# A change to a kernel

A Trainium2 kernel in Tile. Each change is traced through the code before it is run; then its result is given, and at the end why.

## The inputs

From the reference program:

~~~python
D_MODEL = 1024
BATCH = 1
SEQ = 2048
DEPTH = 1
CTX_LEN = 256
GRID_W = 64
MIX_WIDTH = 2 * D_MODEL
CONV_WIDTH = MIX_WIDTH // 2
SSM_WIDTH = MIX_WIDTH - CONV_WIDTH
CONV_TAPS = 31
CONV_PAD = CONV_TAPS // 2
SSM_GROUP = 16
SSM_GROUPS = SSM_WIDTH // SSM_GROUP
SSM_STATE = 64
DT_MIN = 1e-3
DT_MAX = 1e-1
EPS = 1e-6
IN_COLS = 3 * CONV_WIDTH + 2 * SSM_WIDTH
SPLITS = (CONV_WIDTH, 2 * CONV_WIDTH, 3 * CONV_WIDTH, 3 * CONV_WIDTH + SSM_WIDTH)
U_START = 3 * CONV_WIDTH
kernel_name = 'hybrid_conformer_s5_prefix_dit_layer'
_first_inputs = setup_inputs
_narrow_inputs = setup_inputs
~~~

The reference program's inputs, by name, type and shape:

~~~text
x: float32 [1, 2048, 1024]
c: float32 [1, 1024]
ctx: float32 [1, 256, 1024]
c_ctx: float32 [1024]
norm_g: float32 [1, 1024]
w_ada: float32 [1, 1024, 3072]
b_ada: float32 [1, 3072]
w_in: float32 [1, 1024, 5120]
conv_dw: float32 [1, 31, 1024]
conv_db: float32 [1, 1024]
conv_ln_g: float32 [1, 1024]
conv_ln_b: float32 [1, 1024]
ssm_a_re: float32 [1, 2, 64, 64]
ssm_a_im: float32 [1, 2, 64, 64]
ssm_log_dt: float32 [1, 2, 64]
ssm_b_re: float32 [1, 2, 64, 64, 16]
ssm_b_im: float32 [1, 2, 64, 64, 16]
ssm_c_re: float32 [1, 2, 64, 16, 64]
ssm_c_im: float32 [1, 2, 64, 16, 64]
ssm_d: float32 [1, 1024]
ssm_glu_w: float32 [1, 1024, 1024]
ssm_glu_b: float32 [1, 1024]
w_out: float32 [1, 2048, 1024]
final_g: float32 [1024]
~~~

## The kernel

This version passes the check below. Parts that the changes do not touch are left out, as marked.

~~~python
import math
from contextlib import ExitStack
import concourse.bass as bass
import concourse.tile as tile
from concourse import mybir
F32 = mybir.dt.float32
F32R = mybir.dt.float32r
I32 = mybir.dt.int32
AF = mybir.ActivationFunctionType
ALU = mybir.AluOpType
MUL, ADD, SUB = ALU.mult, ALU.add, ALU.subtract
P = 128
D = 1024
SEQ = 2048
CTX = 256
T = 8
NC_ = SEQ // T
NX = CTX // T
NCOL = NC_ + NX
KT = D // P
NB = SEQ // 512
GR = 64
GH = 16
TAPS = 31
PAD = TAPS // 2
GRIDW = 64
ROWS = SEQ // GRIDW
EPS = 1e-6
TOE_PRIO = -600
MAGIC = 12582912.0
TWO_PI = 2.0 * math.pi
S_C, S_NG, S_BA, S_DW, S_DB, S_LG, S_LB, S_GB, S_D = 0, 16, 24, 48, 296, 304, 312, 320, 328
S_W = 344
C_ID, C_INV, C_POS, C_MASK, C_HPI, C_32, C_MAG = 0, 128, 256, 544, 560, 561, 562
C_W = 564
def _rsqrt(nc, pool, v, n, tag):
    it = pool.tile([P, n], I32, tag=f"{tag}i", name=f"{tag}i")
    y = pool.tile([P, n], I32, tag=f"{tag}y", name=f"{tag}y")
    p = pool.tile([P, n], F32, tag=f"{tag}p", name=f"{tag}p")
    nc.vector.tensor_scalar(it, v.bitcast(I32), 1, None, op0=ALU.logical_shift_right)
    nc.vector.tensor_scalar(y, it, -1.0, 1597463007.0, op0=MUL, op1=ADD)
    yf = y.bitcast(F32)
    for _ in range(3):
        nc.vector.scalar_tensor_tensor(p, yf, -0.5, yf, op0=MUL, op1=MUL)
        nc.vector.tensor_tensor(p, p, v, op=MUL)
        nc.vector.scalar_tensor_tensor(yf, p, 1.5, yf, op0=ADD, op1=MUL)
    return yf
class K:
    pass
def build(ctx: ExitStack, tc: tile.TileContext, ins: dict, out: bass.AP):
    nc = tc.nc
    DR = bass.MemoryType.DRAM
    PS = bass.MemoryType.PSUM
    const = ctx.enter_context(tc.tile_pool(name="const", bufs=1))
    dram = ctx.enter_context(tc.tile_pool(name="dram", bufs=1, space=DR))
    wp = ctx.enter_context(tc.tile_pool(name="wp", bufs=2))
    stage = ctx.enter_context(tc.tile_pool(name="stage", bufs=3))
    mm = ctx.enter_context(tc.tile_pool(name="mm", bufs=3, space=PS))
    u_d = [dram.tile([P, SEQ], F32, name=f"u_d{i}") for i in range(KT)]
    uc_d = [dram.tile([P, CTX], F32, name=f"uc_d{i}") for i in range(KT)]
    y_d = [dram.tile([P, SEQ], F32, name=f"y_d{i}") for i in range(KT)]
    sg_d = [dram.tile([P, SEQ], F32, name=f"sg_d{i}") for i in range(KT)]
    cg_d = [dram.tile([P, SEQ], F32, name=f"cg_d{i}") for i in range(KT)]
    cv_d = [dram.tile([P, SEQ], F32, name=f"cv_d{i}") for i in range(KT)]
    toe_d = [dram.tile([P, 240], F32, name=f"toe_d{i}") for i in range(GR // 4)]
    f_d = [dram.tile([P, 2, 4, P], F32, name=f"f_d{i}") for i in range(GR // 4)]
    gate_d = dram.tile([1, D], F32, name="gate_d")
    mix_d = [dram.tile([4, P, 16, P], F32, name=f"mix_d{i}") for i in range(NB)]
    cst = const.tile([P, C_W], F32, name="cst")
    nc.sync.dma_start(cst, ins["consts"])
    sml = const.tile([P, S_W], F32, name="sml")
    nc.sync.dma_start(sml, ins["smalls"])
    ident = cst[:, C_ID:C_ID + P]
    inv = cst[:, C_INV:C_INV + P]
    pos = cst[:, C_POS:C_POS + NCOL]
    mask = cst[:, C_MASK:C_MASK + GH]
    hpi = cst[:, C_HPI:C_HPI + 1]
    lre = const.tile([P, GR, T], F32, name="lre")
    lim = const.tile([P, GR, T], F32, name="lim")
    mag8 = const.tile([P, GR], F32, name="mag8")
    frq = const.tile([P, GR], F32, name="frq")
    frh = const.tile([P, GR], F32, name="frh")
    frl = const.tile([P, GR], F32, name="frl")
    kbr = const.tile([P, GR], F32, name="kbr")
    kbi = const.tile([P, GR], F32, name="kbi")
    ada = const.tile([P, 16, 2], F32, name="ada")
    ga = const.tile([P, KT, 2], F32, name="ga")
    vt, st = nc.vector.tensor_tensor, nc.vector.scalar_tensor_tensor
    vs = nc.vector.tensor_scalar
    act = nc.scalar.activation
    pt = nc.gpsimd.tensor_tensor
    last = [None]
    def mm3(ps, wh, wl, rh, rl, first, end):
        i = nc.tensor.matmul(ps, wh, rh, start=first, stop=False)
        if first and last[0] is not None:
            tc.add_manual_dep(i.ins, last[0].ins.name, mybir.DependencyInfo(
                mybir.DependencyClass.NoSync, mybir.DependencyReason.DATA), reason="order")
        nc.tensor.matmul(ps, wh, rl, start=False, stop=False)
        last[0] = nc.tensor.matmul(ps, wl, rh, start=False, stop=end)
    hh, xraw = {}, {}
    vstack, tstack, xstack, hstack, pstack = (ExitStack() for _ in range(5))
    vp = vstack.enter_context(tc.tile_pool(name="vp", bufs=2))
    tp = tstack.enter_context(tc.tile_pool(name="toe", bufs=1))
    xbp = xstack.enter_context(tc.tile_pool(name="xb", bufs=8))
    hpool = {}
    for nb in (0, 1):
        hpool[nb] = hstack.enter_context(tc.tile_pool(name=f"h{nb}", bufs=1, side="right"))
    nps = pstack.enter_context(tc.tile_pool(name="nps", bufs=1, space=PS))
    order = [None]
    def inorder(i):
        if order[0] is not None:
            tc.add_manual_dep(i.ins, order[0].ins.name, mybir.DependencyInfo(
                mybir.DependencyClass.NoSync, mybir.DependencyReason.DATA), reason="order")
        order[0] = i
    def load_x(pool, nb):
        for k in range(KT):
            xt = pool.tile([P, 512], F32, tag="x", name="xt")
            inorder(nc.sync.dma_start(xt, ins["x_t"][k * P:(k + 1) * P, nb * 512:(nb + 1) * 512]))
            xraw[k, nb] = xt
    def rms(tag, xts, n):
        nt = n // P
        ss = nps.tile([P, n], F32, tag="ss", name="ss")
        for k in range(KT):
            sq = stage.tile([P, n], F32, tag="sa", name="sq")
            act(sq, xts[k], AF.Square)
            q = k % 4
            nc.tensor.matmul(ss[32 * q:32 * q + 32], inv[:, 0:32], sq, start=(k < 4), stop=(k >= 4),
                             skip_group_check=True)
        sc = stage.tile([P, n], F32, tag="sa", name="ssc")
        act(sc, ss, AF.Copy)
        tm = nps.tile([P, nt], F32, tag="misc", name="sst")
        for i in range(nt):
            nc.tensor.matmul(tm[:, i:i + 1], sc[:, i * P:(i + 1) * P], cst[:, C_32:C_32 + 1], start=True, stop=True)
        v = const.tile([P, nt], F32, tag="nv" + tag, name="nv")
        vs(v, tm, EPS, None, op0=ADD)
        rs = _rsqrt(nc, const, v, nt, "nr" + tag)
        rb = nps.tile([P, n], F32, tag="rb", name="rb")
        for i in range(nt):
            dg = stage.tile([P, P], F32, tag="sa", name="dg")
            vs(dg, ident, rs[:, i:i + 1], float(D), op0=MUL, op1=MUL)
            nc.tensor.matmul(rb[:, i * P:(i + 1) * P], inv, dg, start=True, stop=True)
        return rb
    def modulate(xts, rb, n, which, part_of):
        for k in range(KT):
            hi, lo = part_of(k)
            sh_ = ada[:, k, which:which + 1]
            st(xts[k], xts[k], ga[:, k, which:which + 1], rb, op0=MUL, op1=MUL)
            act(hi, xts[k], AF.Identity, bias=sh_)
            st(lo, xts[k], sh_, hi.bitcast(F32), op0=ADD, op1=SUB)
    def xs_of(nb):
        return [xraw[k, nb] for k in range(KT)]
    def part_of(nb):
        def f(k):
            hh[k, nb] = (hpool[nb].tile([P, 512], F32R, tag=f"hi{k}", name="hi"),
                         hpool[nb].tile([P, 512], F32R, tag=f"lo{k}", name="lo"))
            return hh[k, nb]
        return f
    def weights(src, pool=wp, tag=""):
        raw = wp.tile([P, KT, P], F32, tag="wraw", bufs=1, name="wraw")
        nc.sync.dma_start(raw, src)
        return split(raw, pool, tag)
    def split(raw, pool=wp, tag=""):
        hi = pool.tile([P, KT, P], F32R, tag=f"whi{tag}", name="whi")
        lo = pool.tile([P, KT, P], F32R, tag=f"wlo{tag}", name="wlo")
        act(hi, raw, AF.Copy)
        pt(lo, raw, hi.bitcast(F32), op=SUB)
        return hi, lo
    def project(w, rhs, nb):
        ps = mm.tile([P, 512], F32, tag="mm", name="ps")
        for k in range(KT):
            rh, rl = rhs[k, nb]
            mm3(ps, w[0][:, k], w[1][:, k], rh, rl, k == 0, k == KT - 1)
        return ps
    def w_in(ct):
        return weights(ins["w_in"][ct])
    late = K()
    def conv(ct):
        v = vp.tile([P, SEQ], F32, tag="v", name="v")
        row = ct < KT // 2
        if row:
            vq = v.rearrange("p (e c a) -> p a e c", e=2, a=T // 2)
            half = [v.rearrange("p (e r m) -> p e r m", e=2, m=GRIDW // 2)[:, e] for e in range(2)]
        else:
            vq = v.rearrange("p (c a e) -> p a e c", e=2, a=T // 2)
            half = [v.rearrange("p (m e w) -> p e m w", e=2, w=GRIDW)[:, e] for e in range(2)]
        w, w2 = w_in(8 + ct), w_in(ct)
        for nb in range(NB):
            ps = project(w, hh, nb)
            act(vq[:, nb], ps.rearrange("p (j c) -> p j c", j=2), AF.Sigmoid)
            ps = project(w2, hh, nb)
            vt(vq[:, nb], ps.rearrange("p (j c) -> p j c", j=2), vq[:, nb], op=MUL)
            yield
        kw = sml[:, S_DW + TAPS * ct:S_DW + TAPS * (ct + 1)]
        M = GRIDW // 2 if row else ROWS // 2
        shp = [P, ROWS, M] if row else [P, M, GRIDW]
        q_shp = [P, ROWS, M + 1] if row else [P, M + 1, GRIDW]
        def at(t_, lo, hi):
            return t_[:, :, lo:hi] if row else t_[:, lo:hi, :]
        S_ = late.fir.tile(shp, F32, tag="S", name="fS")
        p_ = late.fir.tile(shp, F32, tag="P", name="fP")
        q_ = late.fir.tile(q_shp, F32, tag="Q", name="fQ")
        r_ = late.fir.tile(shp, F32, tag="R", name="fR")
        vt(S_, half[0], half[1], op=ADD)
        tap = (lambda j: kw[:, 2 * j + 15:2 * j + 16], lambda j: kw[:, 2 * j + 14:2 * j + 15],
               lambda j: comb[:, ct, j + 7:j + 8])
        nc.gpsimd.memset(at(q_, 0, 1), 0.0)
        for n, (acc, src, js, o) in enumerate(((p_, half[0], range(-7, 8), 0), (q_, half[1], range(-7, 9), 1),
                                               (r_, S_, range(-7, 9), 0))):
            if n == 1:
                act(at(acc, 1, M + 1), src, AF.Copy, scale=tap[n](0))
            else:
                act(acc, src, AF.Identity, scale=tap[n](0), bias=db[:, n // 2, ct:ct + 1])
            for j in sorted(js, key=abs)[1:]:
                lo_, hi_ = max(-o, -j), min(M, M - j)
                st(at(acc, lo_ + o, hi_ + o), at(src, lo_ + j, hi_ + j), tap[n](j), at(acc, lo_ + o, hi_ + o),
                   op0=MUL, op1=ADD)
        if row:
            y = [v.rearrange("p (a e r b) -> p e r b a", a=T // 2, e=2, r=ROWS)[:, e] for e in range(2)]
            tk = [t_.rearrange("p r (b a) -> p r b a", a=T // 2) for t_ in (p_, r_)]
            qk = [q_[:, :, i:i + M].rearrange("p r (b a) -> p r b a", a=T // 2) for i in range(2)]
        else:
            y = [v.rearrange("p (j m e b) -> p e m b j", j=T, m=M, e=2)[:, e] for e in range(2)]
            tk = [t_.rearrange("p m (b j) -> p m b j", j=T) for t_ in (p_, r_)]
            qk = [q_[:, i:i + M, :].rearrange("p m (b j) -> p m b j", j=T) for i in range(2)]
        vt(y[0], tk[0], qk[0], op=ADD)
        vt(p_, p_, at(q_, 1, M + 1), op=ADD)
        vt(y[1], tk[1], tk[0], op=SUB)
        nc.sync.dma_start(cv_d[ct], v)
        yield
    def scan_in(ct):
        w = w_in(24 + ct)
        for nb in range(NB):
            ps = project(w, hh, nb)
            us = stage.tile([P, 512], F32, tag="sa", name="us")
            act(us.rearrange("p (j c) -> p j c", j=2)[:, ::-1], ps.rearrange("p (j c) -> p j c", j=2), AF.Copy)
            nc.sync.dma_start(u_d[ct][:, (NB - 1 - nb) * 512:(NB - nb) * 512], us)
    def scan_in_ctx(ct, w):
        ps = mm.tile([P, CTX], F32, tag="mm", name="psc")
        for k in range(KT):
            mm3(ps, w[0][:, k], w[1][:, k], late.hch[:, k], late.hcl[:, k], k == 0, k == KT - 1)
        us = stage.tile([P, CTX], F32, tag="sa", name="usc")
        act(us.rearrange("p (j c) -> p j c", j=T)[:, ::-1], ps.rearrange("p (j c) -> p j c", j=T), AF.Copy)
        nc.sync.dma_start(uc_d[ct], us)
    gates = [(16 + ct, cg_d[ct]) for ct in range(KT)] + [(32 + ct, sg_d[ct]) for ct in range(KT)]
    def gate_tile(w, dst, nbs):
        for nb in nbs:
            ps = project(w, hh, nb)
            gs = stage.tile([P, 512], F32, tag="sa", name="gs")
            act(gs, ps, AF.Silu)
            nc.sync.dma_start(dst[:, nb * 512:(nb + 1) * 512], gs)
    with tc.tile_pool(name="wa", bufs=5, side="right") as wap, \
            tc.tile_pool(name="st", bufs=1, side="right") as sp, \
            tc.tile_pool(name="xa", bufs=16, side="right") as xap:
        are = sp.tile([P, GR], F32, name="are")
        aim = sp.tile([P, GR], F32, name="aim")
        ldt = sp.tile([P, GR], F32, name="ldt")
# ... lines 257 to 261 left out
        for i in range(4):
            cr = xbp.tile([P, 2, CTX], F32, tag="x", name="cr")
# ... lines 264 to 266 left out
        for k in range(KT):
            for h in range(2):
                wa = wap.tile([P, 1024], F32, tag="wa", name="wa")
# ... lines 270 to 273 left out
        for ct in range(KT):
            wa = wap.tile([P, KT, P], F32, tag="wa", name="wuc")
# ... lines 276 to 281 left out
        sil = sp.tile([P, KT, 32], F32, name="sil")
# ... lines 283 to 285 left out
        def sm(dt=F32, tag=None):
            cnt[0] += 1
            return sp.tile([P, GR], dt, tag=tag or f"sm{cnt[0]}", name=f"sm{cnt[0]}")
# ... lines 289 to 307 left out
        st(dt_, q, 1.0, s1, op0=ADD, op1=MUL)
        vt(dt_, dt_, s2, op=MUL)
        xr, phi = sm(), sm()
        vt(xr, are, dt_, op=MUL)
        vt(phi, aim, dt_, op=MUL)
        q, s1, s2 = exp_parts(xr)
        mag, em1 = sm(), sm()
        st(mag, q, 1.0, s1, op0=ADD, op1=MUL)
        vt(mag, mag, s2, op=MUL)
        vt(em1, q, s1, op=MUL)
        vt(em1, em1, s2, op=MUL)
        t0 = sm()
        vt(t0, s1, s2, op=MUL)
        vs(t0, t0, 1.0, None, op0=SUB)
        vt(em1, em1, t0, op=ADD)
        vt(t0, mag, mag, op=MUL)
        vt(t0, t0, t0, op=MUL)
        vt(mag8, t0, t0, op=MUL)
        n, ra, r = sm(), sm(), sm()
        vs(n, phi, 1.0 / TWO_PI, MAGIC, op0=MUL, op1=ADD)
        vs(n, n, MAGIC, None, op0=SUB)
# ... lines 329 to 341 left out
        vt(lr1, em1, cs, op=MUL)
        vt(sh, sh, sh, op=MUL)
        st(lr1, sh, -2.0, lr1, op0=MUL, op1=ADD)
        vs(lr, lr1, 1.0, None, op0=ADD)
        vt(li, mag, sn, op=MUL)
        f8, rh = sm(), sm()
        IH = 1.2734375
        IL = T / TWO_PI - IH
        vs(rh, ra, MAGIC / 512.0, MAGIC / 512.0, op0=ADD, op1=SUB)
        vt(ra, ra, rh, op=SUB)
        vs(f8, rh, IH, None, op0=MUL)
        vs(t0, f8, MAGIC, MAGIC, op0=ADD, op1=SUB)
        vt(f8, f8, t0, op=SUB)
        vs(t0, rh, IL, None, op0=MUL)
        st(t0, ra, IH + IL, t0, op0=MUL, op1=ADD)
        st(t0, n, -C3 * T / TWO_PI, t0, op0=MUL, op1=ADD)
        vt(f8, f8, t0, op=ADD)
        vs(t0, f8, MAGIC, MAGIC, op0=ADD, op1=SUB)
        vt(f8, f8, t0, op=SUB)
        nc.vector.tensor_copy(frq, f8)
        vs(frh, f8, 768.0, 768.0, op0=ADD, op1=SUB)
        vt(frl, f8, frh, op=SUB)
# ... lines 364 to 368 left out
        br = tp.tile([P, GR], F32, name="br")
        bi = tp.tile([P, GR], F32, name="bi")
        vt(den, are, are, op=MUL)
        vt(t0, aim, aim, op=MUL)
        vt(den, den, t0, op=ADD)
        nc.vector.reciprocal(den, den)
        vt(br, lr1, are, op=MUL)
        vt(t0, li, aim, op=MUL)
        vt(br, br, t0, op=ADD)
        vt(br, br, den, op=MUL)
        vt(bi, li, are, op=MUL)
        vt(t0, lr1, aim, op=MUL)
        vt(bi, bi, t0, op=SUB)
        vt(bi, bi, den, op=MUL)
        kr, ki = sm(), sm()
        vt(kr, lr, c8, op=MUL)
        vt(t0, li, s8, op=MUL)
        vt(kr, kr, t0, op=ADD)
        vt(ki, li, c8, op=MUL)
        vt(t0, lr, s8, op=MUL)
        vt(ki, ki, t0, op=SUB)
        vt(kbr, kr, br, op=MUL)
        vt(t0, ki, bi, op=MUL)
        vt(kbr, kbr, t0, op=SUB)
        vt(kbi, kr, bi, op=MUL)
        vt(t0, ki, br, op=MUL)
        vt(kbi, kbi, t0, op=ADD)
        pw = [tp.tile([P, GR, T], F32, tag="ff", bufs=2, name="pw") for i in range(2)]
        tw = sp.tile([P, GR, 4], F32, name="tw")
# ... lines 398 to 419 left out
        db = const.tile([P, 2, KT], F32, name="db")
        comb = const.tile([P, KT, 16], F32, name="comb")
# ... lines 422 to 427 left out
        adps = nps.tile([P, 512], F32, tag="misc", name="adps")
# ... lines 429 to 435 left out
        adc = stage.tile([P, 512], F32, tag="sa", name="adc")
        act(adc, adps, AF.Copy)
        adt = nps.tile([P, 4, P], F32, tag="misc", name="adt")
# ... lines 439 to 446 left out
        late.hch = vp.tile([P, KT, CTX], F32R, tag="v", name="hch")
        late.hcl = vp.tile([P, KT, CTX], F32R, tag="v", name="hcl")
        modulate(cxs, rbc, CTX, 1, lambda k: (late.hch[:, k], late.hcl[:, k]))
        rb0 = rms("x", xs_of(0), 512)
        def ctx_in(cts):
            for ct in cts:
                scan_in_ctx(ct, split(uws[ct]))
# ... lines 454 to 461 left out
    hpool[2] = hstack.enter_context(tc.tile_pool(name="h2", bufs=1, side="right", reuse_waits="tile"))
    hpool[3] = hstack.enter_context(tc.tile_pool(name="h3", bufs=1, side="right", reuse_waits="tile"))
# ... lines 464 to 470 left out
    tps = tstack.enter_context(tc.tile_pool(name="tps", bufs=1, space=PS))
    with tc.high_priority(offset=TOE_PRIO):
        tlast = [None]
        for b4 in range(GR // 4):
            g0 = 4 * b4
            bc = tp.tile([P, 4, 4, GH], F32, tag="bc", bufs=2, name="bc")
            for i, nm in enumerate(("b_re", "b_im", "c_re", "c_im")):
                nc.sync.dma_start(bc[:, i], ins[nm][:, g0:g0 + 4, :])
            bb = tp.tile([P, 2, 5, GH], F32, tag="bb", name="bb")
            tb = tp.tile([P, 4, GH], F32, tag="tb", name="tb")
            bbr, bbn = bb[:, 0], bb[:, 1]
            nc.gpsimd.memset(bb[:, :, 4], 0.0)
            a = br[:, g0:g0 + 4].unsqueeze(2).to_broadcast([P, 4, GH])
            b = bi[:, g0:g0 + 4].unsqueeze(2).to_broadcast([P, 4, GH])
            vt(bbr[:, 0:4], bc[:, 0], a, op=MUL)
            vt(tb, bc[:, 1], b, op=MUL)
            vt(bbr[:, 0:4], bbr[:, 0:4], tb, op=SUB)
            vt(bbn[:, 0:4], bc[:, 0], b, op=MUL)
            vt(tb, bc[:, 1], a, op=MUL)
            st(bbn[:, 0:4], bbn[:, 0:4], -1.0, tb, op0=MUL, op1=SUB)
            tz = [tps.tile([P, P], F32, tag=f"tz{d}", name=f"tz{d}") for d in range(2)]
            fs = []
            for h in range(2):
                ff = tp.tile([P, 2, 2, T, GH], F32, tag="ff", bufs=2, name="ff")
                shp = [P, 2, T, GH]
                g_ = slice(g0 + 2 * h, g0 + 2 * h + 2)
                cr, ci = (bc[:, i, 2 * h:2 * h + 2].unsqueeze(2).to_broadcast(shp) for i in (2, 3))
                lr_, li_ = (l[:, g_].unsqueeze(3).to_broadcast(shp) for l in (lre, lim))
                for i, (p, q, op) in enumerate(((lr_, li_, SUB), (li_, lr_, ADD))):
                    pp = tp.tile(shp, F32, tag="pp", bufs=3, name="pp")
                    pt(ff[:, i], cr, p, op=MUL)
                    pt(pp, ci, q, op=MUL)
                    vt(ff[:, i], ff[:, i], pp, op=op)
                nc.sync.dma_start(f_d[b4][:, :, 2 * h:2 * h + 2], ff.rearrange("p i g j h -> p i g (j h)"))
                fs.append(ff)
            for i, w in enumerate((bbr, bbn)):
                for q4 in range(4):
                    for d in range(2):
                        sl = slice(64 * d, 64 * d + 64)
                        m = nc.tensor.matmul(tz[d][32 * q4:32 * q4 + 32],
                                             w[sl, q4:q4 + 2, :].rearrange("p g h -> p (g h)"),
                                             fs[q4 // 2][sl, i, q4 % 2].rearrange("p j h -> p (j h)"),
                                             start=(i == 0), stop=(i == 1), skip_group_check=True)
                        if tlast[0] is not None:
                            tc.add_manual_dep(m.ins, tlast[0].ins.name, mybir.DependencyInfo(
                                mybir.DependencyClass.NoSync, mybir.DependencyReason.DATA), reason="order")
                        tlast[0] = m
            tzs = tp.tile([P, 240], F32, tag="tzs", name="tzs")
            act(tzs[:, 0:128], tz[1], AF.Copy)
            act(tzs[:, 128:240], tz[0][:, 16:128], AF.Copy)
            vt(tzs[:, 112:128], tzs[:, 112:128], tz[0][:, 0:16], op=ADD)
            st(tzs[:, 112:128], mask, sml[:, S_D + b4:S_D + b4 + 1], tzs[:, 112:128], op0=MUL, op1=ADD)
            nc.sync.dma_start(toe_d[b4], tzs)
    with tstack, tc.tile_pool(name="fir", bufs=1, reuse_waits="tile") as late.fir, \
            tc.tile_pool(name="gps", bufs=1, space=PS) as gpp:
        next(c0)
        silg = const.tile([P, KT], F32, name="silg")
        act(silg, sml[:, S_C:S_C + 16:2], AF.Silu)
        gps = gpp.tile([P, 512], F32, name="gps")
        def gate_rows(k):
            for c in range(2):
                wg = stage.tile([P, 512], F32, tag="sa", name="wag")
                nc.sync.dma_start(wg, ins["w_ada"][k * P:(k + 1) * P, 2048 + c * 512:2560 + c * 512])
                nc.tensor.matmul(gps[32 * c:32 * c + 1], silg[:, k:k + 1], wg,
                                 start=(k == 0), stop=(k == KT - 1), skip_group_check=True)
        u = 0
        for i in range(1, KT):
            for _ in conv(i):
                pass
            if i in (1, 2, 4, 6):
                gate_rows(u)
                scan_in(u)
                u += 1
        for i in range(u, KT):
            gate_rows(i)
            scan_in(i)
        for c in range(2):
            gr = stage.tile([1, 512], F32, tag="sa", name="gr")
            act(gr, gps[32 * c:32 * c + 1], AF.Copy)
            nc.sync.dma_start(gate_d[:, c * 512:(c + 1) * 512], gr)
    vstack.close()
    with tc.tile_pool(name="ss", bufs=2, reuse_waits="tile") as s2p, tc.tile_pool(name="ss1", bufs=1, reuse_waits="tile") as s1p, \
            tc.tile_pool(name="ssps", bufs=1, space=PS, reuse_waits="tile") as sps:
        G = 2
        for b in range(GR // G):
            g0 = G * b
            gs_ = slice(g0, g0 + G)
            if b % 2 == 0:
                B_ = [s1p.tile([P, 4, GH], F32, tag=f"B{i}", name=f"B{i}") for i in range(2)]
                for t_, nm in zip(B_, ("b_re", "b_im")):
                    nc.sync.dma_start(t_, ins[nm][:, g0:g0 + 4, :])
                KB = [s2p.tile([P, 4, GH], F32, tag=f"KB{i}", name=f"KB{i}") for i in range(2)]
                kt = s1p.tile([P, 4, GH], F32, tag="kt", name="kt")
                a = kbr[:, g0:g0 + 4].unsqueeze(2).to_broadcast([P, 4, GH])
                c = kbi[:, g0:g0 + 4].unsqueeze(2).to_broadcast([P, 4, GH])
                pt(KB[0], B_[0], a, op=MUL)
                pt(kt, B_[1], c, op=MUL)
                pt(KB[0], KB[0], kt, op=SUB)
                pt(KB[1], B_[0], c, op=MUL)
                pt(kt, B_[1], a, op=MUL)
                pt(KB[1], KB[1], kt, op=ADD)
            h2 = slice((b % 2) * G, (b % 2) * G + G)
            F = s2p.tile([P, 2, G, P], F32, tag="F", name="F")
            nc.sync.dma_start(F, f_d[b // 2][:, :, h2])
            shp = [P, G, T, GH]
            l = [t_[:, gs_].unsqueeze(3).to_broadcast(shp) for t_ in (lre, lim)]
            a = [t_[:, h2].unsqueeze(2).to_broadcast(shp) for t_ in KB]
            X = [s1p.tile(shp, F32, tag=f"X{i}", name=f"X{i}") for i in range(2)]
            xp = s1p.tile(shp, F32, tag="xp", name="xp")
            pt(X[0], a[0], l[0], op=MUL)
            pt(xp, a[1], l[1], op=MUL)
            pt(X[0], X[0], xp, op=SUB)
            pt(X[1], a[0], l[1], op=MUL)
            pt(xp, a[1], l[0], op=MUL)
            pt(X[1], X[1], xp, op=ADD)
            et = sps.tile([P, G, 2, P], F32, tag="et", name="et")
            for g in range(G):
                for i in range(2):
                    nc.tensor.transpose(et[:, g, i], X[i][:, g].rearrange("p j h -> p (j h)"), ident)
            E = s1p.tile([P, G, 2, P], F32, tag="E", name="E")
            act(E, et, AF.Copy)
            sn = s2p.tile([P, G, NCOL], F32, tag="sn", name="sn")
            cs = s2p.tile([P, G, NCOL], F32, tag="cs", name="cs")
            for g in range(G):
                fh, fl = frh[:, g0 + g:g0 + g + 1], frl[:, g0 + g:g0 + g + 1]
                act(cs[:, g], pos, AF.Identity, scale=frq[:, g0 + g:g0 + g + 1], bias=cst[:, C_MAG:C_MAG + 1])
                act(cs[:, g], cs[:, g], AF.Identity, bias=cst[:, C_MAG + 1:C_MAG + 2])
                st(sn[:, g], pos, fh, cs[:, g], op0=MUL, op1=SUB)
                st(sn[:, g], pos, fl, sn[:, g], op0=MUL, op1=ADD)
            vs(sn, sn, -0.5, 0.5, op0=ALU.max, op1=ALU.min)
            act(cs, sn, AF.Abs)
            act(cs, cs, AF.Sin, scale=-6.283185, bias=hpi)
            act(sn, sn, AF.Sin, scale=6.283185)
            U = s2p.tile([P, G, NCOL], F32, tag="U", name="U")
            M = s2p.tile([P, G, P], F32, tag="M", name="M")
            for g in range(G):
# ... lines 607 to 610 left out
                tv = toe_d[gg // 4][32 * (gg % 4):32 * (gg % 4) + GH]
                nc.sync.dma_start(M[:, g], bass.AP(tv.tensor, tv.offset, [[GH, T], [240, GH], [1, P]]))
            S = sps.tile([P, 3, 512], F32, tag="S", name="S")
            Sf = S.rearrange("p a b -> p (a b)")
            for g in range(G):
                for i in range(2):
                    o = (2 * g + i) * NCOL
                    c0 = 0
                    while c0 < NCOL:
                        c1 = min(NCOL, (o + c0) // 512 * 512 + 512 - o)
                        nc.tensor.matmul(Sf[:, o + c0:o + c1], E[:, g, i], U[:, g, c0:c1], start=True, stop=True)
                        c0 = c1
            Sv = Sf[:, 0:2 * G * NCOL].rearrange("p (g i c) -> p g i c", g=G, i=2)
            Sr, Si = Sv[:, :, 0], Sv[:, :, 1]
            W_ = NX + NC_ + NX
            tt = [s1p.tile([P, G, W_], F32, tag=f"t{i}", name=f"t{i}") for i in range(4)]
# ... lines 627 to 634 left out
            for src, dst in ((tt[0], tt[1]), (tt[2], tt[3])):
                for g in range(G):
                    m8 = mag8[:, g0 + g:g0 + g + 1]
                    a, o, i_ = m8[0:64], dst[0:64, g], src[0:64, g]
                    scan(o[:, 0:NX], a.to_broadcast([64, NX]), i_[:, NC_:NCOL], 0.0, op0=MUL, op1=ADD)
                    scan(o[:, NX:NX + NC_ - 1], a.to_broadcast([64, NC_ - 1]), i_[:, 0:NC_ - 1],
                         o[:, NX - 1:NX], op0=MUL, op1=ADD)
                    a, o, i_ = m8[64:128], dst[64:128, g], src[64:128, g]
                    L = NCOL - 1
                    scan(o[:, NX - 1:NX - 1 + L][:, ::-1], a.to_broadcast([64, L]), i_[:, 1:NCOL][:, ::-1], 0.0,
                         op0=MUL, op1=ADD)
            Or, Oi = (tt[i][:, :, NX - 1:NX - 1 + NC_] for i in (1, 3))
            c_, s_ = cs[:, :, 0:NC_], sn[:, :, 0:NC_]
            q0, q1 = tt[0][:, :, 0:NC_], tt[2][:, :, 0:NC_]
            H = [s1p.tile([P, G, NC_], F32, tag=f"H{i}", name=f"H{i}") for i in range(2)]
# ... lines 650 to 655 left out
            Y = sps.tile([P, G, NC_], F32, tag="Y", name="Y")
            for g in range(G):
                nc.tensor.matmul(Y[:, g], M[:, g], U[:, g, 0:NC_], start=True, stop=False)
                nc.tensor.matmul(Y[:, g], F[:, 0, g], H[0][:, g], start=False, stop=False)
                nc.tensor.matmul(Y[:, g], F[:, 1, g], H[1][:, g], start=False, stop=True)
            ys = s1p.tile([P, G, NC_], F32, tag="ys", name="ys")
            act(ys, Y, AF.Gelu_apprx_tanh)
# ... lines 663 to 666 left out
        for ct, dst in gates[:-2]:
            gate_tile(w_in(ct), dst, range(NB))
        ws = [w_in(ct) for ct, _ in gates[-2:]]
        for nb in range(NB):
            for w, (_, dst) in zip(ws, gates[-2:]):
                gate_tile(w, dst, (nb,))
    hstack.close()
    ystack = ExitStack()
    yp = [None, None]
    yp[0] = ystack.enter_context(tc.tile_pool(name="y0", bufs=1, side="right", reuse_waits="tile"))
    gwp = ystack.enter_context(tc.tile_pool(name="gw", bufs=1, side="right", reuse_waits="tile"))
    yp[1] = ystack.enter_context(tc.tile_pool(name="y1", bufs=1, side="right", reuse_waits="tile"))
    lp = ystack.enter_context(tc.tile_pool(name="ln", bufs=1, reuse_waits="tile"))
    gp = ystack.enter_context(tc.tile_pool(name="gl", bufs=2, reuse_waits="tile"))
    lps = ystack.enter_context(tc.tile_pool(name="lnps", bufs=1, space=PS, reuse_waits="tile"))
    yy = {}
    def mixed(nb, k):
        return mix_d[nb].rearrange("t p k q -> p t k q")[:, :, k, :]
    def activated(nb):
        for k in range(KT):
            hi = yp[nb % 2].tile([P, 512], F32R, tag=f"yh{k}", name="yhi")
            lo = yp[nb % 2].tile([P, 512], F32R, tag=f"yl{k}", name="ylo")
            y32 = gp.tile([P, 512], F32, tag="y32", bufs=2, name="y32")
            nc.sync.dma_start(y32, y_d[k][:, nb * 512:(nb + 1) * 512])
            act(hi, y32, AF.Copy)
            vt(lo, y32, hi.bitcast(F32), op=SUB)
            yy[k, nb] = (hi, lo)
    def layer_norm(nb):
        sl = slice(nb * 512, nb * 512 + 512)
        xs = []
        for ct in range(KT):
            if nb % 2 == 0:
                x_ = lp.tile([P, 512], F32, tag=f"lx{ct}", name=f"lx{ct}")
            else:
                if ct % 2 == 0:
                    x2 = wp.tile([P, 2, 512], F32, tag="whi" if ct < 4 else "wlo", name="lx")
                x_ = x2[:, ct % 2]
            nc.sync.dma_start(x_, cv_d[ct][:, sl])
            xs.append(x_)
        sm_ = lp.tile([P, 512], F32, tag="ls", bufs=2, name="lsum")
        pt(sm_, xs[0], xs[1], op=ADD)
        for ct in range(2, KT):
            pt(sm_, sm_, xs[ct], op=ADD)
        mu = lps.tile([P, 512], F32, tag="mu", name="mu")
        nc.tensor.matmul(mu, inv, sm_, start=True, stop=True)
        sq_ = lp.tile([P, 512], F32, tag="ls", bufs=2, name="lsq")
        for ct in range(KT):
            vt(xs[ct], xs[ct], mu, op=SUB)
            if ct == 0:
                act(sq_, xs[ct], AF.Square)
            else:
                s_ = stage.tile([P, 512], F32, tag="sa", name="ls")
                act(s_, xs[ct], AF.Square)
                pt(sq_, sq_, s_, op=ADD)
        va = lps.tile([P, 4], F32, tag="va", name="va")
        for i in range(4):
            nc.tensor.matmul(va[:, i:i + 1], sq_[:, i * P:(i + 1) * P], inv[:, 0:1], start=True, stop=True)
        vv = const.tile([P, 4], F32, tag="nvx", name="vv")
        vs(vv, va, EPS, None, op0=ADD)
        rs = _rsqrt(nc, const, vv, 4, "nrx")
        rb = lps.tile([P, 512], F32, tag="rb", name="rb")
        for i in range(4):
            dg = stage.tile([P, P], F32, tag="sa", name="dgl")
            vs(dg, ident, rs[:, i:i + 1], float(D), op0=MUL, op1=MUL)
            nc.tensor.matmul(rb[:, i * P:(i + 1) * P], inv, dg, start=True, stop=True)
        for ct in range(KT):
            gt = lp.tile([P, 512], F32, tag="lg", bufs=3, name="lg")
            nc.sync.dma_start(gt, cg_d[ct][:, sl])
            vt(xs[ct], xs[ct], rb, op=MUL)
            act(xs[ct], xs[ct], AF.Silu, scale=sml[:, S_LG + ct:S_LG + ct + 1],
                bias=sml[:, S_LB + ct:S_LB + ct + 1])
            vt(xs[ct], xs[ct], gt, op=MUL)
            nc.sync.dma_start(mixed(nb, ct), xs[ct].rearrange("p (t q) -> p t q", q=P))
    gw = []
    activated(0)
    for nb in range(NB):
        layer_norm(nb)
        if nb + 1 < NB:
            activated(nb + 1)
        for ct in range(KT):
            if nb == 0:
                gw.append(weights(ins["glu_w"][ct], gwp, ct))
            gt = gp.tile([P, 512], F32, tag="gg", name="gg")
            nc.sync.dma_start(gt, sg_d[ct][:, nb * 512:(nb + 1) * 512])
            yf = gp.tile([P, 512], F32, tag="yf", name="yf")
            hi, lo = yy[ct, nb]
            vt(yf, hi.bitcast(F32), lo.bitcast(F32), op=ADD)
            ps = project(gw[ct], yy, nb)
            sg = gp.tile([P, 512], F32, tag="gsg", name="gsg")
            act(sg, ps, AF.Sigmoid, bias=sml[:, S_GB + ct:S_GB + ct + 1])
            vt(yf, yf, gt, op=MUL)
            vt(yf, yf, sg, op=MUL)
            nc.sync.dma_start(mixed(nb, KT + ct), yf.rearrange("p (t q) -> p t q", q=P))
    ystack.close()
    with tc.tile_pool(name="wo0", bufs=1, side="right", reuse_waits="tile") as wo0, \
            tc.tile_pool(name="wo1", bufs=1, side="right", reuse_waits="tile") as wo1, \
            tc.tile_pool(name="wo2", bufs=1, side="right", reuse_waits="tile") as wo2, \
            tc.tile_pool(name="ox", bufs=2, reuse_waits="tile") as oxp, \
            tc.tile_pool(name="op1", bufs=1, reuse_waits="tile") as op1, \
            tc.tile_pool(name="op", bufs=2, reuse_waits="tile") as op, \
            tc.tile_pool(name="ops", bufs=3, space=PS, reuse_waits="tile") as ops:
        wo = {}
        for i, k in enumerate(list(range(8, 16)) + list(range(8))):
            wop = wo0 if i < 4 else wo1 if i < 12 else wo2
            if i % 3 == 0:
                raw = wp.tile([P, 1024], F32, tag="wraw", bufs=1, name="wor")
            else:
                raw = oxp.tile([P, 1024], F32, tag="ox", name="wor")
            nc.sync.dma_start(raw, ins["w_out"][k * P:(k + 1) * P, :])
            hi = wop.tile([P, 1024], F32R, tag=f"woh{k}", name="wohi")
            lo = wop.tile([P, 1024], F32R, tag=f"wol{k}", name="wolo")
            act(hi, raw, AF.Copy)
            vt(lo, raw, hi.bitcast(F32), op=SUB)
            wo[k] = (hi, lo)
        gbc = op1.tile([P, 1024], F32, name="gbc")
        fg = op1.tile([P, 1024], F32, name="fg")
        nc.sync.dma_start(gbc, gate_d.broadcast_to([P, 1024]))
        nc.sync.dma_start(fg, ins["b_gate"].broadcast_to([P, 1024]))
        vt(gbc, gbc, fg, op=ADD)
        nc.sync.dma_start(fg, ins["final_g"].broadcast_to([P, 1024]))
        ov = out.rearrange("(c j) d -> j c d", j=T)
        xv = ins["x"].rearrange("(c j) d -> j c d", j=T)
        def mix_in(t_, hf):
            mr = wp.tile([P, 8, P], F32, tag="wlo", name="mr")
            nc.sync.dma_start(mr, mix_d[t_ // 4][t_ % 4][:, 8 * hf:8 * hf + 8])
            mh = op.tile([P, 8, P], F32R, tag="mh", bufs=3, name="mh")
            ml = op.tile([P, 8, P], F32R, tag="ml", bufs=3, name="ml")
            act(mh, mr, AF.Copy)
            vt(ml, mr, mh.bitcast(F32), op=SUB)
            return mh, ml
        def finish(t_, pss):
            xt = oxp.tile([P, 1024], F32, tag="ox", name="ox")
            rows = (t_ // 2, slice((t_ % 2) * P, (t_ % 2 + 1) * P))
            nc.sync.dma_start(xt, xv[rows[0], rows[1], :])
            for hf in range(2):
                cs_ = slice(hf * 512, hf * 512 + 512)
                tm = stage.tile([P, 512], F32, tag="sa", name="tm")
                vt(tm, pss[hf], gbc[:, cs_], op=MUL)
                vt(xt[:, cs_], tm, xt[:, cs_], op=ADD)
            sq = op.tile([P, 1], F32, tag="osq", name="osq")
            jk = op1.tile([P, 1024], mybir.dt.bfloat16, tag="ojk", name="ojk")
            act(jk, xt, AF.Square, accum_out=sq)
            vs(sq, sq, 1.0 / D, EPS, op0=MUL, op1=ADD)
            rs = _rsqrt(nc, op, sq, 1, "ors")
            st(xt, xt, rs, fg, op0=MUL, op1=MUL)
            nc.sync.dma_start(ov[rows[0], rows[1], :], xt)
        for t_ in range(16):
            pool = mm if t_ % 2 == 0 else ops
            pss = [pool.tile([P, 512], F32, tag="mm", name="pso") for _ in range(2)]
            for k8 in (1, 0):
                mh, ml = mix_in(t_, k8)
                for hf in range(2):
                    cs_ = slice(hf * 512, hf * 512 + 512)
                    for k in range(8):
                        w = wo[8 * k8 + k]
                        mm3(pss[hf], mh[:, k], ml[:, k], w[0][:, cs_], w[1][:, cs_],
                            k8 == 1 and k == 0, k8 == 0 and k == 7)
            finish(t_, pss)
_INS = ['x', 'x_t', 'ctx_t', 'w_ada', 'w_in', 'glu_w', 'w_out', 'final_g', 'b_gate', 'a_re', 'a_im', 'log_dt',
        'b_re', 'b_im', 'c_re', 'c_im', 'smalls', 'consts']
def _layout(i):
    import numpy as np
    def chan(v, n):
        return np.asarray(v).reshape(n, P).T
    a = {}
    a['x'] = np.asarray(i['x'])[0]
# ... lines 833 to 835 left out
    a['w_in'] = np.asarray(i['w_in'])[0].reshape(KT, P, 40, P).transpose(2, 1, 0, 3)
    a['glu_w'] = np.asarray(i['ssm_glu_w'])[0].reshape(KT, P, KT, P).transpose(2, 1, 0, 3)
    a['w_out'] = np.asarray(i['w_out'])[0]
    a['final_g'] = np.asarray(i['final_g']).reshape(1, D)
    a['b_gate'] = np.asarray(i['b_ada'])[:, 2 * D:]
# ... lines 841 to 873 left out
def kernel(**inputs):
# ... lines 875 to 879 left out
    arrays, ins = {}, {}
    for name in _INS:
        arr = lay[name]
        arrays[f"in_{name}"] = arr
        ins[name] = nc.dram_tensor(f"in_{name}", arr.shape, mybir.dt.from_np(arr.dtype), kind="ExternalInput").ap()
    out = nc.dram_tensor("out_0", (SEQ, D), F32, kind="ExternalOutput").ap()
# ... lines 886 to 890 left out
~~~

## The check

Each version is built for the chip and then run in the instruction-level simulator with its race detector on. The run must end, and the outputs must be finite and agree with the reference within bounds. A version can fail by a data race, a semaphore race, a deadlock, NaN or inf, wrong values, a read of memory that it has not written, or a refusal by the build. The simulator fills memory that was never written with NaN and refuses most reads of bytes that still belong to an earlier tile. Tile gives a tile its slot at its first write; tiles of one tag take their slots in the order in which the code first writes them, while other ready work may be reordered; a deadlock over slots is found when the kernel is built. The race detector takes semaphore waits and drains, with what follows from them, as order. Queue order serves between TensorE's matmuls and transposes, except in the row-tile case below; on another engine it does not order a compute instruction's write after an earlier compute instruction's read, whatever the distance. It also counts as data races, when nothing orders them, two engines on one PSUM bank and 32-partition quadrant, reads included; two matmuls from different row tiles of one tiling mode into one bank and quadrant; and two Pool instructions in which different Q7 cores both read or both write the same 16 partitions, the cores being counted from each operand's start partition. A wait on an engine's compute instruction covers its earlier compute instructions. Most reads of SBUF or PSUM bytes last written under another tensor's name are refused, padding included.

## Change 1, to the kernel above

~~~diff
--- before.py
+++ after.py
@@ -26,6 +26,7 @@
 GRIDW = 64
 ROWS = SEQ // GRIDW
 EPS = 1e-6
+LN_STEPS = ((-1, 0, 6, 8), (4, 9, 14, 16), (12, 16, 21, 23), (19, 23, 28, 30))
 TOE_PRIO = -600
 MAGIC = 12582912.0
 TWO_PI = 2.0 * math.pi
@@ -117,6 +118,11 @@
             xt = pool.tile([P, 512], F32, tag="x", name="xt")
             inorder(nc.sync.dma_start(xt, ins["x_t"][k * P:(k + 1) * P, nb * 512:(nb + 1) * 512]))
             xraw[k, nb] = xt
+    def diag(rs, nt):
+        dg = stage.tile([P, nt, P], F32, tag="sa", name="dg")
+        st(dg, ident.unsqueeze(1).to_broadcast([P, nt, P]), float(D), rs.unsqueeze(2).to_broadcast([P, nt, P]),
+           op0=MUL, op1=MUL)
+        return dg
     def rms(tag, xts, n):
         nt = n // P
         ss = nps.tile([P, n], F32, tag="ss", name="ss")
@@ -135,10 +141,9 @@
         vs(v, tm, EPS, None, op0=ADD)
         rs = _rsqrt(nc, const, v, nt, "nr" + tag)
         rb = nps.tile([P, n], F32, tag="rb", name="rb")
+        dg = diag(rs, nt)
         for i in range(nt):
-            dg = stage.tile([P, P], F32, tag="sa", name="dg")
-            vs(dg, ident, rs[:, i:i + 1], float(D), op0=MUL, op1=MUL)
-            nc.tensor.matmul(rb[:, i * P:(i + 1) * P], inv, dg, start=True, stop=True)
+            nc.tensor.matmul(rb[:, i * P:(i + 1) * P], inv, dg[:, i], start=True, stop=True)
         return rb
     def modulate(xts, rb, n, which, part_of):
         for k in range(KT):
@@ -537,17 +542,18 @@
         for i in range(1, KT):
             for _ in conv(i):
                 pass
+            if i <= 4:
+                gate_rows(2 * i - 2)
+                gate_rows(2 * i - 1)
             if i in (1, 2, 4, 6):
-                gate_rows(u)
                 scan_in(u)
                 u += 1
-        for i in range(u, KT):
-            gate_rows(i)
-            scan_in(i)
         for c in range(2):
             gr = stage.tile([1, 512], F32, tag="sa", name="gr")
             act(gr, gps[32 * c:32 * c + 1], AF.Copy)
             nc.sync.dma_start(gate_d[:, c * 512:(c + 1) * 512], gr)
+        for i in range(u, KT):
+            scan_in(i)
     vstack.close()
     with tc.tile_pool(name="ss", bufs=2, reuse_waits="tile") as s2p, tc.tile_pool(name="ss1", bufs=1, reuse_waits="tile") as s1p, \
             tc.tile_pool(name="ssps", bufs=1, space=PS, reuse_waits="tile") as sps:
@@ -672,43 +678,48 @@
                 gate_tile(w, dst, (nb,))
     hstack.close()
     ystack = ExitStack()
-    yp = [None, None]
-    yp[0] = ystack.enter_context(tc.tile_pool(name="y0", bufs=1, side="right", reuse_waits="tile"))
-    gwp = ystack.enter_context(tc.tile_pool(name="gw", bufs=1, side="right", reuse_waits="tile"))
-    yp[1] = ystack.enter_context(tc.tile_pool(name="y1", bufs=1, side="right", reuse_waits="tile"))
+    rpool = [ystack.enter_context(tc.tile_pool(name=n, bufs=1, side="right", reuse_waits="tile"))
+             for n in ("y0", "gw0", "gw1", "y1")]
     lp = ystack.enter_context(tc.tile_pool(name="ln", bufs=1, reuse_waits="tile"))
     gp = ystack.enter_context(tc.tile_pool(name="gl", bufs=2, reuse_waits="tile"))
     lps = ystack.enter_context(tc.tile_pool(name="lnps", bufs=1, space=PS, reuse_waits="tile"))
     yy = {}
+    def slot(i, shape, name):
+        return [rpool[i // 4].tile(shape, F32R, tag=f"{n}{i}", name=name + n) for n in ("h", "l")]
     def mixed(nb, k):
         return mix_d[nb].rearrange("t p k q -> p t k q")[:, :, k, :]
     def activated(nb):
         for k in range(KT):
-            hi = yp[nb % 2].tile([P, 512], F32R, tag=f"yh{k}", name="yhi")
-            lo = yp[nb % 2].tile([P, 512], F32R, tag=f"yl{k}", name="ylo")
-            y32 = gp.tile([P, 512], F32, tag="y32", bufs=2, name="y32")
+            if k % 2 == 0:
+                hi2, lo2 = slot((12 if nb % 2 else 0) + k // 2, [P, 2, 512], "y")
+            hi, lo = hi2[:, k % 2], lo2[:, k % 2]
+            y32 = gp.tile([P, 512], F32, tag="y32", name="y32")
             nc.sync.dma_start(y32, y_d[k][:, nb * 512:(nb + 1) * 512])
             act(hi, y32, AF.Copy)
             vt(lo, y32, hi.bitcast(F32), op=SUB)
             yy[k, nb] = (hi, lo)
+    def place(i):
+        tc.add_manual_dep(i.ins, last[0].ins.name, mybir.DependencyInfo(
+            mybir.DependencyClass.NoSync, mybir.DependencyReason.DATA), reason="order")
+        last[0] = i
     def layer_norm(nb):
         sl = slice(nb * 512, nb * 512 + 512)
         xs = []
         for ct in range(KT):
-            if nb % 2 == 0:
-                x_ = lp.tile([P, 512], F32, tag=f"lx{ct}", name=f"lx{ct}")
-            else:
-                if ct % 2 == 0:
+            if ct % 2 == 0:
+                if nb % 2 == 0:
+                    x2 = lp.tile([P, 2, 512], F32, tag=f"lx{ct // 2}", name="lx")
+                else:
                     x2 = wp.tile([P, 2, 512], F32, tag="whi" if ct < 4 else "wlo", name="lx")
-                x_ = x2[:, ct % 2]
-            nc.sync.dma_start(x_, cv_d[ct][:, sl])
-            xs.append(x_)
+            nc.sync.dma_start(x2[:, ct % 2], cv_d[ct][:, sl])
+            xs.append(x2[:, ct % 2])
         sm_ = lp.tile([P, 512], F32, tag="ls", bufs=2, name="lsum")
         pt(sm_, xs[0], xs[1], op=ADD)
         for ct in range(2, KT):
             pt(sm_, sm_, xs[ct], op=ADD)
+        yield
         mu = lps.tile([P, 512], F32, tag="mu", name="mu")
-        nc.tensor.matmul(mu, inv, sm_, start=True, stop=True)
+        place(nc.tensor.matmul(mu, inv, sm_, start=True, stop=True))
         sq_ = lp.tile([P, 512], F32, tag="ls", bufs=2, name="lsq")
         for ct in range(KT):
             vt(xs[ct], xs[ct], mu, op=SUB)
@@ -718,17 +729,18 @@
                 s_ = stage.tile([P, 512], F32, tag="sa", name="ls")
                 act(s_, xs[ct], AF.Square)
                 pt(sq_, sq_, s_, op=ADD)
+        yield
         va = lps.tile([P, 4], F32, tag="va", name="va")
         for i in range(4):
-            nc.tensor.matmul(va[:, i:i + 1], sq_[:, i * P:(i + 1) * P], inv[:, 0:1], start=True, stop=True)
+            place(nc.tensor.matmul(va[:, i:i + 1], sq_[:, i * P:(i + 1) * P], inv[:, 0:1], start=True, stop=True))
         vv = const.tile([P, 4], F32, tag="nvx", name="vv")
         vs(vv, va, EPS, None, op0=ADD)
         rs = _rsqrt(nc, const, vv, 4, "nrx")
+        yield
         rb = lps.tile([P, 512], F32, tag="rb", name="rb")
+        dg = diag(rs, 4)
         for i in range(4):
-            dg = stage.tile([P, P], F32, tag="sa", name="dgl")
-            vs(dg, ident, rs[:, i:i + 1], float(D), op0=MUL, op1=MUL)
-            nc.tensor.matmul(rb[:, i * P:(i + 1) * P], inv, dg, start=True, stop=True)
+            place(nc.tensor.matmul(rb[:, i * P:(i + 1) * P], inv, dg[:, i], start=True, stop=True))
         for ct in range(KT):
             gt = lp.tile([P, 512], F32, tag="lg", bufs=3, name="lg")
             nc.sync.dma_start(gt, cg_d[ct][:, sl])
@@ -737,15 +749,33 @@
                 bias=sml[:, S_LB + ct:S_LB + ct + 1])
             vt(xs[ct], xs[ct], gt, op=MUL)
             nc.sync.dma_start(mixed(nb, ct), xs[ct].rearrange("p (t q) -> p t q", q=P))
-    gw = []
+        yield
+    wo = {}
+    def w_out(i):
+        k = (i + 8) % 16
+        if i % 5 == 0:
+            raw = wp.tile([P, 1024], F32, tag="wraw", bufs=1, name="wor")
+        else:
+            raw = lp.tile([P, 1024], F32, tag=f"lx{i % 5 - 1}", name="wor")
+        nc.sync.dma_start(raw, ins["w_out"][k * P:(k + 1) * P, :])
+        hi, lo = slot(i, [P, 1024], "wo")
+        act(hi, raw, AF.Copy)
+        vt(lo, raw, hi.bitcast(F32), op=SUB)
+        wo[k] = (hi, lo)
+    gw, lns = [], [layer_norm(nb) for nb in range(NB)]
     activated(0)
+    next(lns[0])
+    for ct in range(KT):
+        raw = wp.tile([P, KT, P], F32, tag="whi" if ct % 3 else "wraw", bufs=2 if ct % 3 else 1, name="gwr")
+        nc.sync.dma_start(raw, ins["glu_w"][ct])
+        hi, lo = slot(4 + ct, [P, KT, P], "gw")
+        act(hi, raw, AF.Copy)
+        vt(lo, raw, hi.bitcast(F32), op=SUB)
+        gw.append((hi, lo))
     for nb in range(NB):
-        layer_norm(nb)
         if nb + 1 < NB:
             activated(nb + 1)
         for ct in range(KT):
-            if nb == 0:
-                gw.append(weights(ins["glu_w"][ct], gwp, ct))
             gt = gp.tile([P, 512], F32, tag="gg", name="gg")
             nc.sync.dma_start(gt, sg_d[ct][:, nb * 512:(nb + 1) * 512])
             yf = gp.tile([P, 512], F32, tag="yf", name="yf")
@@ -757,27 +787,21 @@
             vt(yf, yf, gt, op=MUL)
             vt(yf, yf, sg, op=MUL)
             nc.sync.dma_start(mixed(nb, KT + ct), yf.rearrange("p (t q) -> p t q", q=P))
+            for n in range(NB):
+                if 8 * nb + ct in LN_STEPS[n]:
+                    next(lns[n])
+            if nb == NB - 1:
+                if ct < 4:
+                    w_out(ct)
+                if ct > 0:
+                    w_out(ct + 3)
+    for i in range(11, 16):
+        w_out(i)
     ystack.close()
-    with tc.tile_pool(name="wo0", bufs=1, side="right", reuse_waits="tile") as wo0, \
-            tc.tile_pool(name="wo1", bufs=1, side="right", reuse_waits="tile") as wo1, \
-            tc.tile_pool(name="wo2", bufs=1, side="right", reuse_waits="tile") as wo2, \
-            tc.tile_pool(name="ox", bufs=2, reuse_waits="tile") as oxp, \
+    with tc.tile_pool(name="mr", bufs=2, reuse_waits="tile") as mrp, \
             tc.tile_pool(name="op1", bufs=1, reuse_waits="tile") as op1, \
             tc.tile_pool(name="op", bufs=2, reuse_waits="tile") as op, \
             tc.tile_pool(name="ops", bufs=3, space=PS, reuse_waits="tile") as ops:
-        wo = {}
-        for i, k in enumerate(list(range(8, 16)) + list(range(8))):
-            wop = wo0 if i < 4 else wo1 if i < 12 else wo2
-            if i % 3 == 0:
-                raw = wp.tile([P, 1024], F32, tag="wraw", bufs=1, name="wor")
-            else:
-                raw = oxp.tile([P, 1024], F32, tag="ox", name="wor")
-            nc.sync.dma_start(raw, ins["w_out"][k * P:(k + 1) * P, :])
-            hi = wop.tile([P, 1024], F32R, tag=f"woh{k}", name="wohi")
-            lo = wop.tile([P, 1024], F32R, tag=f"wol{k}", name="wolo")
-            act(hi, raw, AF.Copy)
-            vt(lo, raw, hi.bitcast(F32), op=SUB)
-            wo[k] = (hi, lo)
         gbc = op1.tile([P, 1024], F32, name="gbc")
         fg = op1.tile([P, 1024], F32, name="fg")
         nc.sync.dma_start(gbc, gate_d.broadcast_to([P, 1024]))
@@ -787,7 +811,7 @@
         ov = out.rearrange("(c j) d -> j c d", j=T)
         xv = ins["x"].rearrange("(c j) d -> j c d", j=T)
         def mix_in(t_, hf):
-            mr = wp.tile([P, 8, P], F32, tag="wlo", name="mr")
+            mr = mrp.tile([P, 8, P], F32, tag="mr", name="mr")
             nc.sync.dma_start(mr, mix_d[t_ // 4][t_ % 4][:, 8 * hf:8 * hf + 8])
             mh = op.tile([P, 8, P], F32R, tag="mh", bufs=3, name="mh")
             ml = op.tile([P, 8, P], F32R, tag="ml", bufs=3, name="ml")
@@ -795,7 +819,7 @@
             vt(ml, mr, mh.bitcast(F32), op=SUB)
             return mh, ml
         def finish(t_, pss):
-            xt = oxp.tile([P, 1024], F32, tag="ox", name="ox")
+            xt = wp.tile([P, 1024], F32, tag="whi", name="ox")
             rows = (t_ // 2, slice((t_ % 2) * P, (t_ % 2 + 1) * P))
             nc.sync.dma_start(xt, xv[rows[0], rows[1], :])
             for hf in range(2):
~~~

### Trace

**1. The hunks in order.**
- `LN_STEPS`: four step numbers for each of four layer norms.
- `diag`: one `[P, nt, P]` stage tile (tag `sa`) made by one VectorE instruction; `rms` uses `dg[:, i]`.
- `gate_rows` moves to two calls per trip for i = 1..4; the `gr` copies move ahead of the last `scan_in` calls.
- `yp`/`gwp` become `rpool` = y0, gw0, gw1, y1, reached through `slot(i)` with tags `h{i}`, `l{i}`.
- `activated` packs two k into one `[P, 2, 512]` slot.
- `place` threads layer-norm matmuls into the `last` chain.
- `layer_norm` becomes a generator; `lx0..lx3` are `[P, 2, 512]`.
- `w_out(i)` loads output weights into `slot(i)`, with raw tiles in `wraw` or `lx`.
- GLU weights load before the loop, with raw tiles in `whi` or `wraw`.
- The tail drops `wo0..2` and `ox`, adds `mr`, and puts `xt` in `whi`.

**2. `diag`.** Is the operand form legal? `st(dg, ident..., float(D), rs..., op0=MUL, op1=MUL)` gives ident·D·rs, the old product in another order. Both tensor inputs are SBUF and start at partition 0, so the two-quadrant hazard is absent. The broadcasts run along free dims only, as with `br[...].unsqueeze(2).to_broadcast`. For nt = 4 the tile holds 512 fp32 = 2048 bytes, exactly the `sa` size; for the context nt = 2. All of `dg` is written before `dg[:, i]` is read. Each `rb` column block is one start-and-stop matmul, so clearing bits over the bank loses no data. Closed.

**3. `gate_rows`.** Do all eight k still run, in order, before the copy? i = 1 gives 0, 1; i = 2 gives 2, 3; i = 3 gives 4, 5; i = 4 gives 6, 7. `start=(k == 0)` and `stop=(k == KT - 1)` fall on the first and last. The two outputs sit at partitions 0 and 32, different quadrants, and c = 0 and c = 1 accumulate separately. The `gr` copy follows the loop, after k = 7. `scan_in` runs u = 0..3 at i = 1, 2, 4, 6 and 4..7 afterwards, so every `u_d` is written. Closed.

**4. Generator counts.** Could `next` exhaust a generator or leave work undone? Each has four yields: sum, squares, rsqrt, output. Layer norm 0 gets the call before the loop, then 0, 6, 8; the others get four loop steps each. The last is 30, at nb = 3, ct = 6, inside 0..31. The fourth `next` runs the stores and stops on the final yield. All four `mix_d` left halves are therefore written.

**5. Layer-norm slots when interleaved.** Can a later norm ask for a slot whose release comes later in code?
- `ls`, two slots: sum0 before the loop, squares0 at 0, sum1 at 4. Sum0 is last read by the `mu` matmul at 0. Squares1 at 9 follows the `va` read at 6. Sum2 at 12 follows 9; squares2 at 16 follows 14; sum3 at 19 follows 16; squares3 at 23 follows 21.
- `nvx`/`nrx`: rsqrt at 6, 14, 21, 28, with `diag` uses at 8, 16, 23, 30. No new rsqrt falls between a pair.
- `mu` is written at 0, 9, 16, 23, its reads traced in the same step; `va` and `rb` behave likewise.
- `lx`: norm 0 ends at 8, norm 2 opens at 12. `whi`/`wlo`: norm 1 holds four tiles from 4 to 16, norm 3 from 19 to 30. `whi` raws for GLU are finished before step 4 in code.
No reversed request exists. Closed.

**6. `place`.** Does the NoSync chain form a cycle? `place` points from the new matmul to `last[0]`, already traced, and becomes the new `last`. The next `mm3` with `first` depends on it. The `mu` input `sm_` was traced in an earlier step; the `va` and `rb` inputs also precede their matmuls. Every edge goes backward in code, and the slot requests agree with that order. Closed without a cycle.

**7. `slot` lifetimes.** Even `activated` uses slots 0..3, odd 12..15, GLU 4..11. `activated(2)` is traced at nb = 1, after nb = 0's last reads of slots 0..3; `activated(3)` at nb = 2, after nb = 1's reads. At nb = 3, `w_out(0)` takes slot 0, last read in nb = 2. At ct = 1, `w_out(1)` and then `w_out(4)` run: slot 4 held `gw[0]`, last read by the ct = 0 projection. At ct = 7, `w_out(10)` takes `gw[6]`, read at ct = 6. After the loop, 11 takes `gw[7]` and 12..15 take the nb = 3 activations, all read. The list is 0..10 plus 11..15, each once; `k = (i + 8) % 16` covers every k.

**8. Raw tiles.** i = 0, 5, 10, 15 use `wraw`; the rest use `lx0..lx3` through `i % 5 - 1`. Norm 2 stored its last `lx` data at step 23, before `w_out(1)` at 25. `[P, 1024]` and `[P, 2, 512]` both take 4096 bytes. Each raw is fully written by its DMA first.

**9. `wo` after `ystack.close()`.** The final loop reads `wo[...]`, whose pools were closed. Can anything overwrite those bytes? The pools are `side="right"`; `mr`, `op1`, `op` have no side and go to the left. The right holds 16·2·4096 = 131072 bytes. Printed left pools: constants about 10.1 KB, `wp` 20480, `stage` 6144, `mr` 8192, `op1` 10240, `op` 24576 plus small tiles; in all about 80,000. The sum, about 211,100, is inside about 212,800. Since that is near the limit, the old tail checks it: its right weights were also 131072, and `ox` was 8192 where `mr` now stands, with `op1` and `op` unchanged. Thus the left end is where the passing version put it, clear of weights then open on the right. No new right pool is opened. The bytes survive under their own names. Releases are described as depending on all accessors, which includes these late ones; whether the builder rejects an access after a pool's close is not shown in the printed lines, and that stays a residual risk.

**10. Space in the middle phase.** `lx` was 8·2048 and is 4·4096; right was 32768 + 65536 + 32768 and is 4·32768. `gp` keeps two `y32`. No growth.

**11. Tail and engines.** `xt` in `whi` is written by DMA before use; norm 3's `whi` tiles end at 30. `mr` is loaded whole. `lo` for GLU moves from GpSimd to VectorE with both inputs in SBUF at partition 0. No GpSimd instruction touches PSUM.

**12. Weighing.** No printed line gives a race, reversed slot, missing write or overflow. The riskiest new access is the final read of `wo` after `ystack.close()`; the left placement of `mr`, `op1`, `op` with unchanged sizes closes overwriting. The forecast is a pass, with the closed pool as the main doubt.

Verdict before the run: it passes the check (chance of passing: 72 in 100).

### Result

The version passed the check.

## Why change 1 passed

A near version deadlocked:

~~~text
DeadlockException: Deadlock detected!
Tile wor_12025 (needed by I-12026, InstDMACopy from kernel.py::757) is waiting for a slot of tag 'wraw' of pool 'wp' (bufs=1); all of that tag's slots are held by wor_11933.
Tile lx_11689 (needed by I-11690, InstDMACopy from kernel.py::710) is waiting for a slot of tag 'wlo' of pool 'wp' (bufs=2); all of that tag's slots are held by lx_10777, lx_10780.
Tile gwr_10791 (needed by I-10792, InstDMACopy from kernel.py::771) is waiting for a slot of tag 'whi' of pool 'wp' (bufs=2); all of that tag's slots are held by lx_10771, lx_10774.
[cut]
~~~

From that version to this one (the hunks that bear on the fault; 6 others are left out):

~~~diff
--- before.py
+++ after.py
@@ -27,5 +27,5 @@
 ROWS = SEQ // GRIDW
 EPS = 1e-6
-LN_AT, LN_LOAD = (0, 3, 5), 4
+LN_STEPS = ((-1, 0, 6, 8), (4, 9, 14, 16), (12, 16, 21, 23), (19, 23, 28, 30))
 TOE_PRIO = -600
 MAGIC = 12582912.0
@@ -763,15 +766,15 @@
     activated(0)
     next(lns[0])
+    for ct in range(KT):
+        raw = wp.tile([P, KT, P], F32, tag="whi" if ct % 3 else "wraw", bufs=2 if ct % 3 else 1, name="gwr")
+        nc.sync.dma_start(raw, ins["glu_w"][ct])
+        hi, lo = slot(4 + ct, [P, KT, P], "gw")
+        act(hi, raw, AF.Copy)
+        vt(lo, raw, hi.bitcast(F32), op=SUB)
+        gw.append((hi, lo))
     for nb in range(NB):
         if nb + 1 < NB:
             activated(nb + 1)
         for ct in range(KT):
-            if nb == 0:
-                raw = wp.tile([P, KT, P], F32, tag="whi" if ct % 3 else "wraw", bufs=2 if ct % 3 else 1, name="gwr")
-                nc.sync.dma_start(raw, ins["glu_w"][ct])
-                hi, lo = slot(4 + ct, [P, KT, P], "gw")
-                act(hi, raw, AF.Copy)
-                pt(lo, raw, hi.bitcast(F32), op=SUB)
-                gw.append((hi, lo))
             gt = gp.tile([P, 512], F32, tag="gg", name="gg")
             nc.sync.dma_start(gt, sg_d[ct][:, nb * 512:(nb + 1) * 512])
@@ -785,8 +788,7 @@
             vt(yf, yf, sg, op=MUL)
             nc.sync.dma_start(mixed(nb, KT + ct), yf.rearrange("p (t q) -> p t q", q=P))
-            if ct in LN_AT:
-                next(lns[nb])
-            if ct == LN_LOAD and nb + 1 < NB:
-                next(lns[nb + 1])
+            for n in range(NB):
+                if 8 * nb + ct in LN_STEPS[n]:
+                    next(lns[n])
             if nb == NB - 1:
                 if ct < 4:
~~~

The likeliest break was slot order in `wp`. Each `layer_norm` with odd `nb` takes both `whi` and both `wlo` slots when it loads, and frees them only after its last step, behind `place` edges that put its matmuls after earlier projections.

In the passing version all eight `gwr` tiles come before `for nb in range(NB):`, so their five uses of `whi` precede norm 1's load at step 4. Nothing that norm 1 waits for needs `whi` afterwards.

The near version requested `gwr` inside the loop at `nb == 0`, and loaded norm 1 at the end of `ct` 4 (`LN_LOAD`). At `ct` 5 the tag is again `whi` (5 % 3 = 2). The message shows it: `gwr_10791` waits for `whi`, held by `lx_10771` and `lx_10774`. Those wait for norm 1's later steps in `nb` 1. Through `place` these follow projection `ct` 5 of `nb` 0, which needs that `gwr`: a cycle. The `place` link is read from the code; the message names only the slots. The waits of `lx_11689` and `wor_12025` are likely downstream.

The deciding rule, from the code and the message: tiles of one tag get slots in code order, so a request must not precede in code the work that frees its slot while that work waits for the request. The new step numbers alone, with `gwr` still in the loop, were not run; by the code they would free norm 1 later, at 16.

On a chip. No chip run of this version is shown, and a pass in the simulator leaves that open.

The trace in hindsight. Step 5 decided it: "`whi` raws for GLU are finished before step 4 in code" is the fact the near version lacked, and step 6's chain explains why it matters. Recounted: four yields per norm; norm 1 from 4 to 16; norm 3 from 19 to 30; slots 0 to 15 each reused once by `w_out`. Step 9's left-side placement rested on a guess about pools without `side`. Its doubt, whether a tile may be read after `ystack.close()`, is settled for the build and simulator by the pass. Step 12 ranked that doubt above the slot order, which the near version shows to be the sharper risk.

To carry over. When generator steps are interleaved with a loop that shares a `bufs`-limited tag, list that tag's requests in code order and check that no request falls where all of that tag's slots are held by tiles whose last reads are chained, here by `place`, behind work needing the request.
